# A change to a kernel

A Trainium2 kernel in raw Bass. Each change is traced through the code before it is run; then its result is given, and at the end why.

## The inputs

From the reference program:

~~~python
D_MODEL = 1024
BATCH = 1
SEQ = 256
DEPTH = 1
HEAD_DIM = 64
DIL_GROUPS = ((128, 1), (512, 4), (2048, 16))
N_DIL_GROUPS = 3
DIL_HEADS = 4
MOBA_HEADS = 8
MOBA_BLOCK = 256
MOBA_TOPK = 3
MOBA_Q_CHUNK = 16
N_SELF_HEADS = N_DIL_GROUPS * DIL_HEADS + MOBA_HEADS
REL_BUCKETS = 32
REL_MAX_DIST = 2048
N_MEM = 256
CROSS_HEADS = 4
CROSS_HEAD_DIM = 128
PEER_HEADS = 8
PEER_N_KEYS = 128
PEER_N_EXPERTS = PEER_N_KEYS * PEER_N_KEYS
PEER_KEY_DIM = 256
PEER_TOPK = 16
PEER_TOKEN_CHUNK = 128
RMS_EPS = 1e-6
NEG_INF = -1e30
DIL_WIDTH = N_DIL_GROUPS * 3 * DIL_HEADS * HEAD_DIM
MOBA_WIDTH = 3 * MOBA_HEADS * HEAD_DIM
GATE_WIDTH = 2 * D_MODEL
IN_COLS = DIL_WIDTH + MOBA_WIDTH + GATE_WIDTH
kernel_name = 'hybrid_dilated_moba_peer_layer'
_drawn_inputs = setup_inputs
def setup_inputs(seed: int = 0) -> dict:
    key = jax.random.key(seed)
    ks = jax.random.split(key, 20)
    f32 = jnp.float32
    D = D_MODEL
    def nrm(k, shape, scale):
        return jax.random.normal(k, shape, f32) * scale
    def gain(k, shape):
        return 1.0 + 0.05 * jax.random.normal(k, shape, f32)
    wa = DIL_HEADS * HEAD_DIM
    wb = MOBA_HEADS * HEAD_DIM
    wc = CROSS_HEADS * CROSS_HEAD_DIM
    return {
        'x': nrm(ks[0], (BATCH, SEQ, D), 1.0),
        'mem': nrm(ks[1], (BATCH, N_MEM, D), 1.0),
        'rel_bias': nrm(ks[2], (REL_BUCKETS, N_SELF_HEADS), 0.5),
        'g_mix': gain(ks[3], (DEPTH, D)),
        'w_in': nrm(ks[4], (DEPTH, D, IN_COLS), D ** -0.5),
        'b_gate': nrm(ks[5], (DEPTH, GATE_WIDTH), 0.02),
        'w_branch_a': nrm(ks[6], (DEPTH, wa, D), wa ** -0.5),
        'w_branch_b': nrm(ks[7], (DEPTH, wb, D), wb ** -0.5),
        'w_out': nrm(ks[8], (DEPTH, D, D), D ** -0.5),
        'g_cross': gain(ks[9], (DEPTH, D)),
        'g_mem': gain(ks[10], (DEPTH, D)),
        'w_q_cross': nrm(ks[11], (DEPTH, D, wc), D ** -0.5),
        'w_kv_cross': nrm(ks[12], (DEPTH, D, 2 * wc), D ** -0.5),
        'w_o_cross': nrm(ks[13], (DEPTH, wc, D), wc ** -0.5),
        'g_ffn': gain(ks[14], (DEPTH, D)),
        'w_q_peer': nrm(ks[15], (DEPTH, D, PEER_HEADS * PEER_KEY_DIM), D ** -0.5),
        'peer_sub_keys': nrm(ks[16], (DEPTH, 2, PEER_N_KEYS, PEER_KEY_DIM // 2), (PEER_KEY_DIM // 2) ** -0.5),
        'peer_u': nrm(ks[17], (DEPTH, PEER_N_EXPERTS, D), D ** -0.5),
        'peer_v': nrm(ks[18], (DEPTH, PEER_N_EXPERTS, D), 0.5),
        'g_final': gain(ks[19], (D,)),
    }
def setup_inputs(seed=0):
    import zlib
    import numpy as np
    out = dict(_drawn_inputs(seed))
    spreads = {}
    factors = {'b_gate': 5.849, 'g_cross': 2.932}
    for name, (base, spread) in spreads.items():
        noise = np.random.default_rng([zlib.crc32(name.encode()), seed]).standard_normal(out[name].shape)
        drawn = base * np.exp(spread * noise) if base else spread * noise
        out[name] = jnp.asarray(drawn.astype(out[name].dtype))
    for name, factor in factors.items():
        out[name] = (out[name] * factor).astype(out[name].dtype)
    return out
~~~

## The kernel

This version passes the check below. Parts that the changes do not touch are left out, as marked.

~~~python
from contextlib import ExitStack
import numpy as np
import concourse.bass as bass
from concourse import mybir
ALU = mybir.AluOpType
ACT = mybir.ActivationFunctionType
AX = mybir.AxisListType
F32 = mybir.dt.float32
# ... lines 9 to 14 stand in the diff
TILES = S // P
CHUNKS = D // P
HEAD_DIM = 64
DIL_HEADS, DIL_GROUPS = 4, 3
# ... lines 19 to 21 left out
CROSS_HEADS, CROSS_DIM = 4, 128
PEER_HEADS, PEER_KEYS, TOPK = 8, 128, 16
# ... lines 24 to 43 left out
RAW_RING = 2
SPLIT_RING = 3
RING = 8
GROUP = 2
DIAGS = 4
UNITS = TILES * PEER_HEADS
SLOTS = UNITS * TOPK
GROUPS = SLOTS // GROUP
BUFFERS = 17
SINGLES_FROM = 10
# ... lines 54 to 56 left out
BLOCKS = 20
GATHERED_KEYS = PEER_KEYS - BLOCKS
GATHERED = GATHERED_KEYS * PEER_KEYS
# ... lines 60 to 68 stand in the diff
PICK_STEPS_EARLY, PICK_STEPS_LATE = 4, 3
def over_slots(unit, first, last):
# ... lines 71 to 76 left out
ROUTED_AS = {unit: n for n, unit in enumerate([0] + list(EARLY_ROUTES) + list(LATE_ROUTES))}
# ... lines 78 to 84 left out
for unit, begun in LATE_ROUTES.items():
    for step, at in LATE_STEPS.items():
        ROUTE_AT.setdefault(begun + at, []).append((unit, step))
    RANKS_BEHIND[(begun + 1) // GROUP] = unit
    TOP_BEHIND[(begun + 5) // GROUP] = unit
    ROWS_BEHIND[(begun + 9) // GROUP] = unit
    GATES_AT[begun + 10] = unit
# ... lines 92 to 100 stand in the diff
ONEHOT_AT = {}
GATHER_GATES_BEHIND = {}
# ... lines 103 to 121 stand in the diff
OWN_PLACE = SPLIT_RING
QUERY_UNITS = PEER_HEADS - QUERIES_FIRST
QUERY_SLOTS = QUERY_UNITS * TOPK
BANKS = 4
# ... lines 126 to 129 left out
LOADED_EARLY = {"qkv2": None, "qpeer0": None, "qpeer2": None, "qpeer5": 6, "qpeer6": 7, "qpeer7": 1}
EARLY_BEHIND = {"out1": "qpeer0", "kv0": "qpeer5", "kv1": "qpeer6", "kv2": "qpeer2", "qpeer4": "qpeer7"}
# ... lines 132 to 141 stand in the diff
    for n in range(SLOTS):
        waiting = [b for b in waiting if not GIVEN_FROM.get(b, SLOTS) <= n < BACK.get(b, SLOTS)]
        b = JOINS[n] if n in JOINS else waiting.pop(0)
        waiting.append(b)
# ... lines 146 to 149 left out
BUFFER_OF_SLOT, SLOT_BEFORE = ring_order()
LAST_IN = {b: max(n for n, other in enumerate(BUFFER_OF_SLOT[:BACK.get(b, SLOTS)]) if other == b) for b in GIVEN_FROM}
# ... lines 152 to 163 left out
    before = PANEL_BEFORE.get(name, PANELS[n - SPLIT_RING if n < LAST_SPLIT else n - 1])
# ... lines 165 to 176 left out
def product_order():
    order = []
    def add(name, engine):
        order.append((name, engine))
# ... lines 181 to 225 left out
        for half in range(2):
# ... lines 227 to 250 left out
    for i in range(GROUPS):
        if i - 1 in QUERY_BEHIND:
            add(f"qpeer{QUERY_BEHIND[i - 1]}", "act")
        if i - 3 in QUERY_BEHIND:
            add(f"key_score{QUERY_BEHIND[i - 3]}", "act")
# ... lines 256 to 263 stand in the diff
            add(f"token_gates{GATHER_GATES_BEHIND[i]}", "act")
    return order
PRODUCTS = product_order()
PLACE = {name: n for n, (name, _) in enumerate(PRODUCTS)}
# ... lines 268 to 271 left out
    before = [other for other, _ in PRODUCTS[:PLACE[name]] if BANK_OF[other] == BANK_OF[name]]
# ... lines 273 to 275 left out
def taken_count(name):
    return sum(1 for other, _ in PRODUCTS[:PLACE[name] + 1] if TAKER[other] == TAKER[name])
# ... lines 278 to 283 left out
def build(nc, x_in, mem_in, rel_bias, panels, keys_in, experts, up_in, gain_cols, gain_rows, ident_in,
          onehot_in, mask_in, iota_in, count_in, out):
    with ExitStack() as ctx:
        def sb(name, shape, dt=F32):
            return ctx.enter_context(nc.sbuf_tensor(name, shape, dt))
        def sem(name):
            return ctx.enter_context(nc.semaphore(name))
# ... lines 291 to 298 left out
        late_ring = sb("late_ring", [P, 2 * SPLIT_RING + 2, 2 * D])
        with (nc.sbuf_tensor("h_hi", [P, CHUNKS, S], F32R) as h_hi,
              nc.sbuf_tensor("h_lo", [P, CHUNKS, S], F32R) as h_lo):
# ... lines 302 to 311 stand in the diff
        gains = sb("gains", [P, 48])
        half_b = sb("half_b", [P, 16])
        iota = sb("iota", [P, PAIRS])
# ... lines 315 to 323 stand in the diff
        work = sb("work", [P, TOPK * PAIRS])
        neg_max = sb("neg_max", [P, SOFTMAXES, TILES])
        row_max = sb("row_max", [P, SOFTMAXES, TILES])
        row_sum = sb("row_sum", [P, SOFTMAXES, TILES])
# ... lines 328 to 357 left out
        diag = sb("diag", [P, DIAGS, P])
# ... lines 359 to 365 left out
        def part(at, *shape):
# ... lines 367 to 407 left out
        def slot(n):
            return at_buffer(buffer_of(n))
        low_half, high_half = slice(0, P // 2), slice(P // 2, P)
        crossed = raw[:, (RAW_LOADED.index("qpeer4") + 1) % RAW_RING, 0:D]
# ... lines 412 to 427 stand in the diff
        def expert_lists(first, last):
            return by_lists[:, 1, first * TOPK:last * TOPK]
# ... lines 430 to 461 left out
        ps = ctx.enter_context(nc.psum_tensor("ps", [P, BANKS, 512], F32))
# ... lines 463 to 476 left out
        final_row_in = sem("final_row_in")
        product_ready = sem("product_ready")
        taken = {"act": sem("taken_act"), "dve": sem("taken_dve")}
# ... lines 480 to 517 left out
        first_step = sem("first_step")
        rest_step = sem("rest_step")
        slot_in = [sem(f"slot_in{i}") for i in range(BUFFERS)]
        slot_free = sem("slot_free")
        dots_ready = sem("dots_ready")
        acts_ready = sem("acts_ready")
        diag_ready = sem("diag_ready")
# ... lines 525 to 531 left out
        table_used = sem("table_used")
        count_in_place = sem("count_in_place")
        list_step = sem("list_step")
# ... lines 535 to 537 left out
        blocks_gated = sem("blocks_gated")
        blocks_weighed = sem("blocks_weighed")
        crossed_out = sem("crossed_out")
        crossed_summed = sem("crossed_summed")
# ... lines 542 to 555 left out
        def bank(name):
            return y[:, 0, 0:512] if name in IN_Y else ps[:, BANK_OF[name], :]
        NORM = {"mix": 0, "mem": 1, "cross": 2, "final": 3}
# ... lines 559 to 573 left out
        block = ctx.enter_context(nc.Block())
# ... lines 575 to 640 left out
        def _(pe):
            def begin(name):
                before = product_before(name)
                if before:
                    pe.wait_ge(taken[TAKER[before]], taken_count(before))
                return bank(name)
# ... lines 647 to 719 left out
                def add(weights, moving, k, first=False, last=False):
                    for blk in range(2):
                        at = k * S + blk * P
                        mm = pe.matmul(b[:, blk * S:(blk + 1) * S], weights[:, at:at + P], moving[:, k, :],
                                       start=first and blk == 0, stop=last, skip_group_check=True)
                    return mm
# ... lines 726 to 795 left out
            for branch, first_chunk, chunks in (("A", 0, 2), ("B", 2, 4)):
                for c in range(4):
# ... lines 798 to 800 left out
                    for i in range(2):
                        col = (2 * c + i) * P % width
                        for k in range(chunks):
                            at = k * width + col
# ... lines 805 to 820 left out
            def start_output(t, half):
                cols = slice(half * 512, (half + 1) * 512)
# ... lines 823 to 863 left out
            def cross_output(t):
                for j in range(2):
                    w_high, w_low = panel(f"ocross{j}")
                    dst = y[:, t, j * 512:(j + 1) * 512]
                    for k in range(CROSS_HEADS):
# ... lines 869 to 873 left out
                        cols = slice(k * 512, (k + 1) * 512)
# ... lines 875 to 887 left out
            def first_query_product():
                w_high, w_low = panel("qpeer0")
                b = begin("qpeer0_0")
                def high_part(chunks):
                    for k in chunks:
                        cols = slice(k * S, (k + 1) * S)
# ... lines 894 to 935 left out
            def use_group(t, i):
                pe.wait_ge(diag_ready, i + 1)
                for n in range(i * GROUP, (i + 1) * GROUP):
                    row = slot(n)
                    for half in range(2):
                        at = D + half * 512
                        mm = pe.matmul(y[:, t, half * 512:(half + 1) * 512], diag[:, n % DIAGS, :],
                                       row[:, at:at + 512], start=False, stop=False,
                                       skip_group_check=True)
                    mm.then_inc(slot_free, 1)
# ... lines 946 to 972 left out
            def use_pair(t, i, first):
                pe.wait_ge(diag_ready, i + 1)
                a, b = i * GROUP, i * GROUP + 1
                for half in range(2):
                    cols = slice(half * 512, (half + 1) * 512)
                    down = slice(D + half * 512, D + (half + 1) * 512)
                    for rows in (low_half, high_half):
                        straight = pe.matmul(y[rows, t, cols], diag[rows, a % DIAGS, rows], slot(a)[rows, down],
                                             start=False, stop=False, skip_group_check=True)
                    for rows, to in ((low_half, high_half), (high_half, low_half)):
                        across = pe.matmul(ps[to, half, :], diag[rows, b % DIAGS, rows], slot(b)[rows, down],
# ... lines 984 to 997 stand in the diff
                    b = begin(f"row_turn{t}_{half}")
                    for k in range(4):
                        c = 4 * half + k
                        mm = pe.transpose(b[:, k * P:(k + 1) * P], h_rows[:, t, c * P:(c + 1) * P], ident[:])
                    mm.then_inc(product_ready, 1)
# ... lines 1003 to 1016 stand in the diff
                pe.wait_ge(gate_step, max(gated_count(u) for u in range(*units)))
                pe.transpose(b[:, 0:P], expert_lists(*units), ident[:])
                pe.transpose(b[:, P:2 * P], gate_lists(*units), ident[:]).then_inc(product_ready, 1)
            def token_gates(q):
# ... lines 1021 to 1024 left out
                for j in range(CHUNK):
                    for piece in range(PIECES):
                        mm = pe.matmul(sums[:, :, j], onehots[q % 2][:, :, j],
                                       lists[:, piece, :, q % 2 * CHUNK + j], start=(piece == 0),
                                       stop=(piece == PIECES - 1))
# ... lines 1030 to 1036 stand in the diff
                    mm = pe.matmul(y[:, t, cols], in_block_acts[:, block, t * P:(t + 1) * P], down[:, cols],
                                   start=False, stop=False, skip_group_check=True)
                if t:
                    mm.then_inc(blocks_weighed if block == BLOCKS - 1 else table_used, 1)
            first_of_tile = 0
            last_unit = (UNITS - 1) * TOPK // GROUP
            for i in range(last_unit):
                t = i // (GROUPS // TILES)
                if i == 0:
                    query_product(2, 0)
                    for name in LAST_IN_CROSSED:
                        pe.wait_ge(taken[TAKER[name]], taken_count(name))
                if i == 4:
# ... lines 1050 to 1056 stand in the diff
                if i in (0, 5):
                    query_turn(2, i // 5)
# ... lines 1059 to 1063 left out
                    half_query(QUERY_BEHIND[i - 1], 1)
                if i - 3 in QUERY_BEHIND:
# ... lines 1066 to 1073 stand in the diff
                    token_gates(GATHER_GATES_BEHIND[i])
# ... lines 1075 to 1089 stand in the diff
                                   row[:, at:at + 512], start=False, stop=False, skip_group_check=True)
                    if s == TOPK - 1 and half == 0:
                        mm.then_inc(first_half_summed, 1)
                mm.then_inc(slot_free, 1)
        @block.scalar
        def _(act):
# ... lines 1096 to 1103 left out
            def split_panel(n):
# ... lines 1105 to 1109 left out
                if n >= SPLIT_RING:
                    act.wait_ge(product_ready, PLACE[place_free_behind(n)] + 1)
                nc.scalar.copy(split_parts(n)[0], raw_panel(n)).then_inc(w_hi_ready, 1)
# ... lines 1113 to 1118 left out
            def take(name):
                act.wait_ge(product_ready, PLACE[name] + 1)
                return bank(name)
            def took(instruction):
                instruction.then_inc(taken["act"], 1)
# ... lines 1124 to 1138 left out
            def turned(stage, dst, gain, first=0):
                for c in range(first, 4):
                    b = take(f"turn_{stage}{c}")
                    for k in range(2):
                        i = nc.scalar.activation(dst[:, 2 * c + k, :], b[:, k * S:(k + 1) * S], ACT.Copy,
                                                 scale=gains[:, gain + 2 * c + k:gain + 2 * c + k + 1])
# ... lines 1145 to 1165 left out
            def take_gate(j):
                pace(f"gate{j}")
                b = take(f"gate{j}")
                for k in range(2):
                    at = 2 * j + k
# ... lines 1171 to 1220 left out
            def take_queries(j):
                b = take(f"qcross{j}")
                took(nc.scalar.activation(qcT[:, 2 * j:2 * j + 2, :].rearrange("p a b -> p (a b)"), b, ACT.Copy,
                                          scale=-(CROSS_DIM ** -0.5)))
# ... lines 1225 to 1256 left out
            def rows_square(t, half):
                cols = slice(half * 512, (half + 1) * 512)
# ... lines 1259 to 1286 left out
            def weigh(u, g):
                act.wait_ge(dots_ready, u * (TOPK // GROUP) + (g + 1))
# ... lines 1289 to 1292 left out
                act.wait_ge(acts_ready, u * (TOPK // GROUP) + (g + 1))
                for s in range(g * GROUP, (g + 1) * GROUP):
                    i = nc.scalar.activation(acts[:, s:s + 1], acts[:, s:s + 1], ACT.Copy,
                                             scale=gathered_gates(u)[:, s:s + 1])
                i.then_inc(weights_ready, 1)
                act.wait_ge(weights_ready, u * (TOPK // GROUP) + (g + 1))
                if u or g * GROUP >= DIAGS - GROUP:
                    act.wait_ge(slot_free, u * TOPK + (GROUP * (g + 1) - DIAGS))
                for s in range(g * GROUP, (g + 1) * GROUP):
                    i = nc.scalar.activation(diag[:, s % DIAGS, :], ident[:], ACT.Copy, scale=acts[:, s:s + 1])
                i.then_inc(diag_ready, 1)
# ... lines 1304 to 1336 left out
            rows_root(1)
            expert_softmax(0)
# ... lines 1339 to 1349 stand in the diff
                    took(nc.scalar.copy(rowsT[:, 4 * half:4 * half + 4, t * P:(t + 1) * P],
# ... lines 1351 to 1360 stand in the diff
                nc.scalar.copy(ranked[:, 1, 1, :], ranked_i[:, 1, :]).then_inc(ranks_cast, 1)
            def cast_top(u):
                act.wait_ge(top_ready, ROUTED_AS[u] + 1)
                nc.scalar.copy(top_places[:], top_at[:]).then_inc(top_cast, 1)
                nc.scalar.activation(neg_top[:], top[:, 0:1], ACT.Copy, scale=-1.0).then_inc(top_negated, 1)
                act.wait_ge(top_negated, late_place(u))
            def cast_rows(u):
                act.wait_ge(pick_step, picked_count(u))
                nc.scalar.copy(expert_rows(u), expert_lists(u, u + 1)).then_inc(experts_ready, 1)
            def take_up(j):
                b = take(f"up{j}")
                if j % 4 == 0:
                    act.wait_ge(slot_free, LAST_IN[(14, 10, 12)[j // 4]] + 1)
                took(nc.scalar.activation(in_block_acts[:, 2 * j:2 * j + 2, :].rearrange("p a b -> p (a b)"), b,
                                          ACT.Gelu))
# ... lines 1376 to 1381 stand in the diff
            for i in range((UNITS - 1) * TOPK // GROUP):
                weigh(i // (TOPK // GROUP), i % (TOPK // GROUP))
# ... lines 1384 to 1410 left out
                if i in TAKE_UP_BEHIND:
                    take_up(TAKE_UP_BEHIND[i])
# ... lines 1413 to 1426 stand in the diff
            act.wait_ge(first_half_summed, 1)
            nc.scalar.activation(last_squares[:, 0:512], y[:, 1, 0:512], ACT.Square, scale=D ** -0.5,
                                 accum_out=half_sq[:, 0:1]).then_inc(half_sq_ready, 1)
            act.wait_ge(slot_free, UNITS * TOPK)
# ... lines 1431 to 1443 left out
        def _(dve):
            def take(name):
                dve.wait_ge(product_ready, PLACE[name] + 1)
                return bank(name)
            def took(instruction):
                instruction.then_inc(taken["dve"], 1)
            split = [0]
            def split_panel(n):
                dve.wait_ge(w_hi_ready, n + 1)
                high, low = split_parts(n)
                nc.vector.tensor_tensor(low, raw_panel(n), high.bitcast(F32), ALU.subtract).then_inc(w_lo_ready, 1)
# ... lines 1455 to 1487 left out
            nc.vector.tensor_scalar(half_b[:], gains[:, 32:48], 0.5, None, ALU.mult).then_inc(half_b_ready, 1)
# ... lines 1489 to 1647 left out
            def route_step_of(u, k):
# ... lines 1649 to 1676 left out
                elif k == 6:
# ... lines 1678 to 1681 left out
                    at = 0
# ... lines 1683 to 1775 left out
            def route_others():
# ... lines 1777 to 1796 left out
                nc.vector.tensor_scalar(neg_top[:], top[:, 0:1], -1.0, None, ALU.mult).then_inc(rest_step, 1)
# ... lines 1798 to 1809 left out
            def gate_weights(u):
                if u == 1:
                    nc.vector.tensor_copy(expert_lists(0, 1), expert_f[:])
                done = 3 * ROUTED_AS[u]
                dve.wait_ge(top_exp_ready, ROUTED_AS[u] + 1)
                nc.vector.reciprocal(top_inv[:], top_sum[:]).then_inc(gate_step, 1)
                dve.wait_ge(gate_step, done + 1)
                nc.vector.tensor_scalar(gate_lists(u, u + 1), top_exp[:], top_inv[:, 0:1], None, ALU.mult
                                        ).then_inc(gate_step, 1)
                dve.wait_ge(gate_step, done + 2)
# ... lines 1820 to 1824 left out
            def dot(n):
# ... lines 1826 to 1828 left out
                if n >= len(FIRST_BUFFERS) + 2 and not stepped and not single_before:
                    if s % GROUP:
                        dve.wait_ge(dots_ready, n // GROUP)
                    else:
                        dve.wait_ge(first_dots, n // GROUP)
                dve.wait_ge(slot_in[buffer_of(n)], landed_count(n))
                row = slot(n)[:, 0:D]
# ... lines 1836 to 1848 left out
            def lay_block_rows():
                nc.vector.tensor_scalar(block_rows,
                                        count_row[:, 0:BLOCKS].unsqueeze(2).to_broadcast([P, BLOCKS, LISTED]),
                                        float(GATHERED_KEYS), None, ALU.add).then_inc(count_step, 1)
                dve.wait_ge(count_step, 2)
            def take_lists(t):
# ... lines 1855 to 1880 stand in the diff
                elif q == 0:
                    dve.wait_ge(slot_free, LAST_IN[11] + 1)
                tokens = slice(q * CHUNK, (q + 1) * CHUNK)
                nc.vector.tensor_tensor(onehots[q % 2], counts[:],
                                        column_of[:, tokens].unsqueeze(1).to_broadcast([P, PEER_KEYS, CHUNK]),
                                        ALU.is_equal).then_inc(onehot_ready, 1)
            def listed_gates(q):
# ... lines 1888 to 1892 left out
                if k >= 2:
                    dve.wait_ge(product_ready, PLACE[f"token_gates{2 * k - 3}"] + 1)
                tokens = slice(k * LISTED, (k + 1) * LISTED)
                shape = [P, BLOCKS, LISTED]
                nc.vector.tensor_tensor(in_block, block_rows,
                                        row_of[:, tokens].unsqueeze(1).to_broadcast(shape), ALU.is_equal
                                        ).then_inc(onehot_step, 1)
                dve.wait_ge(onehot_step, k + 1)
# ... lines 1901 to 1910 stand in the diff
                dve.wait_ge(slot_free, (UNITS - 1) * TOPK + s - DIAGS + 1)
                nc.vector.tensor_scalar(diag[:, s % DIAGS, :], ident[:], acts[:, s:s + 1],
                                        gathered_gates(UNITS - 1)[:, s:s + 1], ALU.mult, ALU.mult
                                        ).then_inc(last_diag, 1)
# ... lines 1915 to 1922 left out
            def list_last_rows():
                choice_step(UNITS - 1, 0)
                for half in range(2):
                    nc.vector.tensor_scalar(last_rows_f[:, half, :], expert_lists(UNITS - 1, UNITS)[:, TOPK - HALVED:], 2.0,
                                            float(half), ALU.mult, ALU.add).then_inc(last_rows_step, 1)
# ... lines 1928 to 1938 stand in the diff
                for half in range(2):
                    cols = slice(half * 512, (half + 1) * 512)
                    nc.vector.scalar_tensor_tensor(x[:, t, cols], y[:, t, cols], rstd[:, n, t:t + 1],
                                                   g_final_row[:, cols], ALU.mult, ALU.mult
                                                   ).then_inc(final_ready, 1)
            for n in range((UNITS - 1) * TOPK):
# ... lines 1945 to 1955 left out
                if n in WEIGHTS_AT:
                    weigh_acts(WEIGHTS_AT[n])
                if n in ONEHOT_AT:
                    listed_gates(ONEHOT_AT[n])
# ... lines 1960 to 1972 stand in the diff
                                    ).then_inc(first_sq_ready, 1)
            nc.vector.tensor_tensor(gained, y[:, 1, 0:512], g_final_row[:, 0:512], ALU.mult
# ... lines 1975 to 1978 left out
            nc.vector.scalar_tensor_tensor(x[:, 1, 512:D], y[:, 1, 512:D], rstd[:, n, 1:2], g_final_row[:, 512:D],
                                           ALU.mult, ALU.mult).then_inc(final_ready, 1)
        @block.gpsimd
        def _(pool):
# ... lines 1983 to 1995 left out
            for j in range(8):
                pool.wait_ge(taken["act"], taken_count(f"gate{j}"))
                g = gate_pair(j)
                nc.gpsimd.tensor_scalar(g, g, 0.5, 0.5, ALU.mult, ALU.add).then_inc(gates_ready, 1)
            for c in range(4):
                pool.wait_ge(taken["dve"], taken_count(f"branchB{c}"))
# ... lines 2002 to 2009 left out
            for i in range(2):
                pool.wait_ge(taken["act"], taken_count(f"cross_o{i}_1"))
# ... lines 2012 to 2022 left out
            for n in range(SLOTS - HALVED):
# ... lines 2024 to 2029 left out
                if n == OWN_PLACE_OVER:
                    pool.wait_ge(product_ready, PLACE["ocross1_1"] + 1)
                if n == FIRST_BUFFERS.index(10):
                    pool.wait_ge(product_ready, PLACE["qpeer0_1"] + 1)
# ... lines 2034 to 2043 stand in the diff
                if SLOT_BEFORE[n] is not None:
                    wait_apart(pool, slot_free, SLOT_BEFORE[n] + 1)
# ... lines 2046 to 2054 left out
            for i in range(HALVED):
                n = SLOTS - HALVED + i
                wait_apart(pool, slot_free, SLOT_BEFORE[n] + 1)
# ... lines 2058 to 2086 left out
def shape_constants():
# ... lines 2088 to 2090 left out
    for at in range(LINE):
# ... lines 2092 to 2095 left out
        for head in range(SELF_HEADS):
            group = head // DIL_HEADS
# ... lines 2098 to 2101 left out
    return np.eye(P, dtype=np.float32), onehot, mask, iota, np.arange(PEER_KEYS, dtype=np.float32)[None]
# ... lines 2103 to 2105 left out
def kernel(**inputs):
# ... lines 2107 to 2119 left out
    up = a["peer_u"][0][GATHERED:].reshape(BLOCKS, P, CHUNKS, P).transpose(0, 3, 2, 1).reshape(BLOCKS, P, D)
# ... lines 2121 to 2136 left out
~~~

## The check

Each version is built for the chip and then run in the instruction-level simulator with its race detector on. The run must end, and the outputs must be finite and agree with the reference within bounds. A version can fail by a data race, a semaphore race, a deadlock, NaN or inf, wrong values, a read of memory that it has not written, or a refusal by the build. The simulator fills memory that was never written with NaN and refuses most reads of bytes that still belong to an earlier tile.

## Change 1, to the kernel above

~~~diff
--- before.py
+++ after.py
@@ -9,6 +9,7 @@
 F32R = mybir.dt.float32r
 U32 = mybir.dt.uint32
 BF16 = mybir.dt.bfloat16
+F16 = mybir.dt.float16
 P = 128
 D = 1024
 S = 256
@@ -60,9 +61,10 @@
 CHUNK = 16
 LISTED = 2 * CHUNK
 TOKEN_CHUNKS = S // CHUNK
-PIECES = 3
+PIECES = 2
 SUMS = 3
 TO_WHOLE = 1.5 * 2 ** 23
+GATE_SCALE = 2.0 ** 14
 ROUTE_STEPS = 15
 WAITING_STEPS = (2, 3, 4, 7, 8, 9, 10, 13, 14)
 RANK_STEPS_EARLY, RANK_STEPS_LATE = 9, 8
@@ -92,9 +94,14 @@
 LAST_ROWS_AT = LATE_ROUTES[UNITS - 1] + 12
 TURN_BEHIND = {7: 0, 9: 1}
 TAKE_TURN_BEHIND = {8: 0, 10: 1}
-UP_FROM = 36
-UP_BEHIND = {UP_FROM + b: b for b in range(BLOCKS)}
-TAKE_UP_BEHIND = {UP_FROM + 2 * j + 2: j for j in range(BLOCKS // 2)}
+UP_FROM, UP_TO = 36, 60
+UP_PARTS = 2
+UP_BEHIND, TAKE_UP_BEHIND = {}, {}
+for n in range(UP_PARTS * BLOCKS):
+    group = UP_FROM + n * (UP_TO - UP_FROM) // (UP_PARTS * BLOCKS)
+    UP_BEHIND.setdefault(group, []).append((n // UP_PARTS, n % UP_PARTS))
+    if n % (2 * UP_PARTS) == 2 * UP_PARTS - 1:
+        TAKE_UP_BEHIND[group + 1] = n // (2 * UP_PARTS)
 LISTS_BEHIND = {46: 0, 61: 1}
 LISTS_AT = {97: 0, 127: 1}
 COUNT_AT = 90
@@ -103,19 +110,19 @@
 TAKE_GATES_BEHIND = {}
 WEIGHTS_AT = {}
 for q in range(TOKEN_CHUNKS):
-    begun = 112 + 4 * q
+    begun = 118 + 4 * q
     ONEHOT_AT[begun] = q
     GATHER_GATES_BEHIND[(begun + 2) // GROUP] = q
     TAKE_GATES_BEHIND[(begun + 2) // GROUP + 1] = q
-    if q % 2:
-        WEIGHTS_AT[begun + 8] = q // 2
-DOWN_FROM, DOWN_TO = 92, 115
+    WEIGHTS_AT[begun + 7] = q
+DOWN_FROM, DOWN_TO = 94, 117
 DOWN_BEHIND = {}
 for b in range(BLOCKS):
     for t in range(TILES):
         group = DOWN_FROM + (TILES * b + t) * (DOWN_TO - DOWN_FROM) // (TILES * BLOCKS)
         DOWN_BEHIND.setdefault(group, []).append((b, t))
-FINISHED_BEHIND, FINISHED_AT = 117, 238
+SQUARED_BEHIND = 118
+PLAIN_LAST = 2
 PLAIN_GROUPS = (PEER_HEADS * TOPK // GROUP,)
 QUERY_BEHIND = {10: 3, 15: 4, 20: 5, 25: 6, 32: 7}
 LAST_SPLIT = PANELS.index("qpeer2")
@@ -132,10 +139,10 @@
 RAW_LOADED = [name for name in PANELS if name not in LOADED_EARLY]
 FIRST_BUFFERS = [0, 5, 8, 2, 3, 4, 9, 10, 11, 12]
 PRODUCT_BUFFER = 13
-JOINS = {22: 14, 24: 15, 58: 6, 67: 7, 79: 1, 190: 11, 196: 16}
-JOINED_BEHIND = {190: "token_gates15"}
-GIVEN_FROM = {15: 67, 14: 70, 10: 85, 11: 97, 12: 100}
-BACK = {JOINS[n]: n for n in (190, 196)}
+JOINS = {22: 14, 24: 15, 58: 6, 67: 7, 79: 1, 134: 16, 194: 11}
+JOINED_BEHIND = {134: f"up{BLOCKS // 2 - 1}", 194: f"token_gates{TOKEN_CHUNKS - 1}"}
+GIVEN_FROM = {15: 67, 14: 70, 10: 86, 11: 102, 12: 104}
+BACK = {JOINS[n]: n for n in JOINED_BEHIND}
 def ring_order():
     waiting, user = list(FIRST_BUFFERS), {}
     buffers, before = [], []
@@ -256,8 +263,9 @@
         if i in TURN_BEHIND:
             for half in range(2):
                 add(f"row_turn{TURN_BEHIND[i]}_{half}", "act")
-        if i in UP_BEHIND and UP_BEHIND[i] % 2:
-            add(f"up{UP_BEHIND[i] // 2}", "act")
+        for b, part in UP_BEHIND.get(i, ()):
+            if b % 2 and part == UP_PARTS - 1:
+                add(f"up{b // 2}", "act")
         if i in LISTS_BEHIND:
             add(f"lists{LISTS_BEHIND[i]}", "dve")
         if i in GATHER_GATES_BEHIND:
@@ -302,10 +310,9 @@
             pass
         with nc.sbuf_tensor("rowsT", [P, CHUNKS, S], F32) as rowsT:
             pass
-        gate_sums = sb("gate_sums", [P, SUMS, BLOCKS, LISTED])
-        sb("behind_sums", [P, CHUNKS * S - SUMS * LISTED * BLOCKS])
-        counts = sb("counts", [P, PEER_KEYS, CHUNK], BF16)
-        gates_even = sb("gates_even", [P, PIECES, BLOCKS, LISTED], BF16)
+        sb("in_rowsT", [P, CHUNKS * S])
+        counts = sb("counts", [P, PEER_KEYS, CHUNK], F16)
+        gates_even = sb("gates_even", [P, PIECES, BLOCKS, LISTED], F16)
         used = PEER_KEYS * CHUNK // 2 + PIECES * BLOCKS * LISTED // 2
         sb("behind_counts", [P, CHUNKS * S - used])
         ident = sb("ident", [P, P])
@@ -315,9 +322,9 @@
         keysT = sb("keysT", [P, 2, PEER_KEYS])
         with nc.sbuf_tensor("qpT", [P, 2, 2, S], F32) as qpT:
             pass
-        row_of = sb("row_of", [P, S], BF16)
-        column_of = sb("column_of", [P, S], BF16)
-        gate_piece = sb("gate_piece", [P, PIECES, S], BF16)
+        row_of = sb("row_of", [P, S], F16)
+        column_of = sb("column_of", [P, S], F16)
+        gate_piece = sb("gate_piece", [P, PIECES, S], F16)
         gate_rest = sb("gate_rest", [P, P])
         count_row = sb("count_row", [P, PEER_KEYS])
         sb("behind_queries", [P, P])
@@ -412,16 +419,17 @@
         behind_gain = raw[:, RAW_LOADED.index("qpeer4") % RAW_RING, D:2 * D]
         behind_crossed = raw[:, (RAW_LOADED.index("qpeer4") + 1) % RAW_RING, D:2 * D]
         part_of_list = BLOCKS * LISTED // 2
-        gates_odd = behind_gain[:, 0:PIECES * part_of_list].bitcast(BF16).rearrange(
+        gates_odd = behind_gain[:, 0:PIECES * part_of_list].bitcast(F16).rearrange(
             "p (a b t) -> p a b t", a=PIECES, b=BLOCKS)
-        in_block, block_rows = (behind_crossed[:, at:at + part_of_list].bitcast(BF16).rearrange(
+        in_block, block_rows = (behind_crossed[:, at:at + part_of_list].bitcast(F16).rearrange(
             "p (b t) -> p b t", b=BLOCKS) for at in (0, part_of_list))
         given = late_ring[:, 0:2 * SPLIT_RING, :].rearrange("p a b -> p (a b)")
         products_at = LATE[PRODUCT_BUFFER - RING] * PANEL
         products = [given[:, products_at + i * D:products_at + (i + 1) * D] for i in range(2)]
         in_block_acts = given[:, 0:BLOCKS * S].rearrange("p (b t) -> p b t", b=BLOCKS)
-        onehots = [given[:, at:at + PEER_KEYS * CHUNK // 2].bitcast(BF16).rearrange("p (e t) -> p e t", e=PEER_KEYS)
+        onehots = [given[:, at:at + PEER_KEYS * CHUNK // 2].bitcast(F16).rearrange("p (e t) -> p e t", e=PEER_KEYS)
                    for at in (8 * D, 9 * D)]
+        gate_sums = given[:, 5 * D:5 * D + SUMS * CHUNK * BLOCKS].rearrange("p (s b t) -> p s b t", s=SUMS, b=BLOCKS)
         tables = [x[:, 0, :], x[:, 1, :]] + [given[:, at:at + D] for at in (6 * D, 7 * D)]
         last_squares, gained = given[:, 5 * D:6 * D], given[:, 6 * D:6 * D + 512]
         by_lists = scores.rearrange("p (u c) -> p u c", u=UNITS)
@@ -984,14 +992,22 @@
                                            start=first, stop=False, skip_group_check=True)
                 straight.then_inc(slot_free, 1)
                 across.then_inc(slot_free, 1)
-            def sum_crossed(t):
-                pe.wait_ge(crossed_out, t + 1)
-                for half in range(2):
+            def sum_crossed(t, halves):
+                for half in halves:
+                    pe.wait_ge(crossed_out, 2 * t + half + 1)
                     cols = slice(half * 512, (half + 1) * 512)
                     for rows, to in ((low_half, high_half), (high_half, low_half)):
                         mm = pe.matmul(y[to, t, cols], ident[rows, rows], crossed[rows, cols],
                                        start=False, stop=False, skip_group_check=True)
                 mm.then_inc(crossed_summed, 1)
+            def use_alone(t, n, at):
+                row = slot(n)
+                for rows, to in ((low_half, high_half), (high_half, low_half)):
+                    straight = pe.matmul(y[rows, t, 0:512], at[rows, rows], row[rows, D:D + 512],
+                                         start=False, stop=False, skip_group_check=True)
+                    across = pe.matmul(ps[to, 1, :], at[rows, rows], row[rows, D + 512:2 * D],
+                                       start=False, stop=False, skip_group_check=True)
+                return straight, across
             def row_turn(t):
                 pe.wait_ge(h_rows_ready, t + 1)
                 for half in range(2):
@@ -1003,14 +1019,16 @@
             def table(j):
                 pe.wait_ge(table_in[j % len(tables)], 16 * (j // len(tables) + 1))
                 return tables[j % len(tables)]
-            def up_product(block):
+            def up_product(block, part_of_it):
                 name = f"up{block // 2}"
-                b = bank(name) if block % 2 else begin(name)
+                b = bank(name) if block % 2 or part_of_it else begin(name)
                 up = table(block)
-                for k in range(CHUNKS):
+                chunks = CHUNKS // UP_PARTS
+                for k in range(part_of_it * chunks, (part_of_it + 1) * chunks):
                     mm = pe.matmul(b[:, block % 2 * S:(block % 2 + 1) * S], up[:, k * P:(k + 1) * P], rowsT[:, k, :],
                                    start=(k == 0), stop=(k == CHUNKS - 1))
-                mm.then_inc(product_ready if block % 2 else table_used, 1)
+                if part_of_it == UP_PARTS - 1:
+                    mm.then_inc(product_ready if block % 2 else table_used, 1)
             def turn_lists(t):
                 b = begin(f"lists{t}")
                 units = (t * PEER_HEADS, (t + 1) * PEER_HEADS)
@@ -1030,7 +1048,7 @@
                 mm.then_inc(product_ready, 1)
             def weigh_block(block, t):
                 if block == 0:
-                    pe.wait_ge(blocks_gated, TOKEN_CHUNKS // 2)
+                    pe.wait_ge(blocks_gated, TOKEN_CHUNKS)
                 down = table(BLOCKS + block)
                 for half in range(2):
                     cols = slice(half * 512, (half + 1) * 512)
@@ -1050,7 +1068,7 @@
                     query_product(2, 1)
                 if i in PLAIN_GROUPS:
                     use_group(t, i)
-                    pe.wait_ge(crossed_out, 1)
+                    pe.wait_ge(crossed_out, 2)
                     first_of_tile = i + 1
                 else:
                     use_pair(t, i, i == first_of_tile)
@@ -1066,8 +1084,8 @@
                     key_score(QUERY_BEHIND[i - 3])
                 if i in TURN_BEHIND:
                     row_turn(TURN_BEHIND[i])
-                if i in UP_BEHIND:
-                    up_product(UP_BEHIND[i])
+                for block, part_of_it in UP_BEHIND.get(i, ()):
+                    up_product(block, part_of_it)
                 if i in LISTS_BEHIND:
                     turn_lists(LISTS_BEHIND[i])
                 if i in GATHER_GATES_BEHIND:
@@ -1075,15 +1093,25 @@
                 for block, tile in DOWN_BEHIND.get(i, ()):
                     weigh_block(block, tile)
                 if i == first_of_tile + 1 and t:
-                    sum_crossed(0)
+                    sum_crossed(0, range(2))
             for g in range(SINGLES_FROM // GROUP):
-                use_pair(1, last_unit + g, False)
-            sum_crossed(1)
+                pe.wait_ge(diag_ready, last_unit + g + 1)
+                for n in range((last_unit + g) * GROUP, (last_unit + g + 1) * GROUP):
+                    straight, across = use_alone(1, n, diag[:, n % DIAGS, :])
+                    across.then_inc(slot_free, 1)
+                if g == 2:
+                    sum_crossed(1, [0])
             for s in range(SINGLES_FROM, TOPK):
                 pe.wait_ge(last_diag, s - SINGLES_FROM + 1)
                 if s >= TOPK - HALVED:
                     pe.wait_ge(last_down_in[s - (TOPK - HALVED)], 16)
                 row = slot((UNITS - 1) * TOPK + s)
+                if s < TOPK - PLAIN_LAST:
+                    straight, across = use_alone(1, (UNITS - 1) * TOPK + s, diag[:, s % DIAGS, :])
+                    across.then_inc(slot_free, 1)
+                    continue
+                if s == TOPK - 1:
+                    sum_crossed(1, [1])
                 for half in range(2):
                     at = D + half * 512
                     mm = pe.matmul(y[:, 1, half * 512:(half + 1) * 512], diag[:, s % DIAGS, :],
@@ -1339,11 +1367,11 @@
             for take_step in (take_query_tile, take_turned_query, take_scores_tile):
                 for h in range(2):
                     take_step(h, 1)
-            def take_crossed(t):
-                act.wait_ge(slot_free, (UNITS - 1) * TOPK + SINGLES_FROM if t else PEER_HEADS * TOPK)
+            def take_crossed(t, half, used):
+                act.wait_ge(slot_free, used)
                 if t:
                     act.wait_ge(crossed_summed, t)
-                nc.scalar.copy(crossed, ps[:, 0:2, :].rearrange("p a b -> p (a b)")).then_inc(crossed_out, 1)
+                nc.scalar.copy(crossed[:, half * 512:(half + 1) * 512], ps[:, half, :]).then_inc(crossed_out, 1)
             def take_row_turn(t):
                 for half in range(2):
                     b = take(f"row_turn{t}_{half}")
@@ -1351,10 +1379,12 @@
                                         b.rearrange("p (k c) -> p k c", k=4)))
             def take_gates(q):
                 b = take(f"token_gates{q}")
-                if q >= 2 * SUMS:
-                    act.wait_ge(blocks_gated, q // 2 - SUMS + 1)
-                took(nc.scalar.copy(gate_sums[:, q // 2 % SUMS, :, q % 2 * CHUNK:(q % 2 + 1) * CHUNK],
-                                    b[:, 0:CHUNK * BLOCKS].rearrange("p (b t) -> p b t", b=BLOCKS)))
+                if q == 0:
+                    act.wait_ge(slot_free, LAST_IN[12] + 1)
+                if q >= SUMS:
+                    act.wait_ge(blocks_gated, q - SUMS + 1)
+                took(nc.scalar.activation(gate_sums[:, q % SUMS], b[:, 0:CHUNK * BLOCKS].rearrange(
+                    "p (b t) -> p b t", b=BLOCKS), ACT.Copy, scale=1.0 / GATE_SCALE))
             def cast_ranks(u):
                 act.wait_ge(route_step, ranked_count(u))
                 nc.scalar.activation(ranked[:, 1, 0, :], ranked_i[:, 0, :], ACT.Copy, scale=float(PEER_KEYS))
@@ -1376,6 +1406,7 @@
             def final_squares(t):
                 nc.scalar.activation(x[:, t, :], y[:, t, :], ACT.Square,
                                      accum_out=sumsq[:, NORM["final"], t:t + 1]).then_inc(sumsq_ready, 1)
+            def final_root(t):
                 act.wait_ge(meansq_ready, NORM["final"] + t + 1)
                 nc.scalar.activation(root[:, NORM["final"], t:t + 1], meansq[:, NORM["final"], t:t + 1],
                                      ACT.Sqrt).then_inc(root_ready, 1)
@@ -1413,14 +1444,20 @@
                 if i in TAKE_GATES_BEHIND:
                     take_gates(TAKE_GATES_BEHIND[i])
                 if i == PEER_HEADS * TOPK // GROUP:
-                    take_crossed(0)
-                if i == FINISHED_BEHIND:
+                    for half in range(2):
+                        take_crossed(0, half, PEER_HEADS * TOPK)
+                if i == SQUARED_BEHIND:
                     act.wait_ge(blocks_weighed, 1)
                     final_squares(0)
             for g in range(SINGLES_FROM // GROUP):
                 weigh(UNITS - 1, g)
-            take_crossed(1)
+                if g == 0:
+                    final_root(0)
+                if g == 2:
+                    take_crossed(1, 0, (UNITS - 1) * TOPK)
             for s in range(SINGLES_FROM, TOPK):
+                if s == TOPK - 1:
+                    take_crossed(1, 1, UNITS * TOPK - PLAIN_LAST)
                 act.wait_ge(last_dot, s - SINGLES_FROM + 1)
                 nc.scalar.activation(acts[:, s:s + 1], dots[:, s:s + 1], ACT.Gelu).then_inc(last_act, 1)
             load_sqrt_table()
@@ -1855,26 +1892,19 @@
                 b = take(f"lists{t}")
                 picked, weight = b[:, 0:P], b[:, P:2 * P]
                 cols = slice(t * P, (t + 1) * P)
-                done = 6 * t
+                done = 3 * t
                 nc.vector.tensor_scalar(gate_rest[:], picked, 1.0 / PEER_KEYS, 0.5 / PEER_KEYS - 0.5, ALU.mult, ALU.add
                                         ).then_inc(list_step, 1)
-                nc.vector.tensor_copy(gate_piece[:, 0, cols], weight)
+                nc.vector.tensor_scalar(gate_piece[:, 0, cols], weight, GATE_SCALE, None, ALU.mult)
                 dve.wait_ge(list_step, done + 1)
                 nc.vector.tensor_scalar(row_of[:, cols], gate_rest[:], TO_WHOLE, TO_WHOLE, ALU.add, ALU.subtract
                                         ).then_inc(list_step, 1)
                 dve.wait_ge(list_step, done + 2)
-                nc.vector.tensor_tensor(gate_rest[:], weight, gate_piece[:, 0, cols], ALU.subtract
-                                        ).then_inc(list_step, 1)
+                nc.vector.scalar_tensor_tensor(gate_piece[:, 1, cols], weight, GATE_SCALE, gate_piece[:, 0, cols],
+                                               ALU.mult, ALU.subtract).then_inc(list_step, 1)
                 took(nc.vector.scalar_tensor_tensor(column_of[:, cols], row_of[:, cols], -float(PEER_KEYS), picked,
                                                     ALU.mult, ALU.add))
                 dve.wait_ge(list_step, done + 3)
-                nc.vector.tensor_copy(gate_piece[:, 1, cols], gate_rest[:]).then_inc(list_step, 1)
-                dve.wait_ge(list_step, done + 4)
-                nc.vector.tensor_tensor(gate_rest[:], gate_rest[:], gate_piece[:, 1, cols], ALU.subtract
-                                        ).then_inc(list_step, 1)
-                dve.wait_ge(list_step, done + 5)
-                nc.vector.tensor_copy(gate_piece[:, 2, cols], gate_rest[:]).then_inc(list_step, 1)
-                dve.wait_ge(list_step, done + 6)
             def onehot(q):
                 if q >= 2:
                     dve.wait_ge(product_ready, PLACE[f"token_gates{q - 2}"] + 1)
@@ -1901,10 +1931,10 @@
                 shape = [P, PIECES, BLOCKS, LISTED]
                 nc.vector.tensor_tensor((gates_even, gates_odd)[k % 2][:], in_block.unsqueeze(1).to_broadcast(shape),
                                         gate_piece[:, :, tokens].unsqueeze(2).to_broadcast(shape), ALU.mult)
-            def weigh_acts(k):
-                dve.wait_ge(taken["act"], taken_count(f"token_gates{2 * k + 1}"))
-                part_of_acts = in_block_acts[:, :, k * LISTED:(k + 1) * LISTED]
-                nc.vector.tensor_tensor(part_of_acts, part_of_acts, gate_sums[:, k % SUMS], ALU.mult
+            def weigh_acts(q):
+                dve.wait_ge(taken["act"], taken_count(f"token_gates{q}"))
+                part_of_acts = in_block_acts[:, :, q * CHUNK:(q + 1) * CHUNK]
+                nc.vector.tensor_tensor(part_of_acts, part_of_acts, gate_sums[:, q % SUMS], ALU.mult
                                         ).then_inc(blocks_gated, 1)
             def last_weight_diag(s):
                 dve.wait_ge(last_act, s - SINGLES_FROM + 1)
@@ -1928,11 +1958,13 @@
                 dve.wait_ge(last_rows_step, 2)
                 nc.vector.tensor_copy(last_rows[:].rearrange("p a b -> p (a b)"),
                                       last_rows_f[:].rearrange("p a b -> p (a b)")).then_inc(last_rows_ready, 1)
-            def finish(t):
+            def final_mean(t):
                 n = NORM["final"]
                 dve.wait_ge(sumsq_ready, TILES * n + t + 1)
                 nc.vector.tensor_scalar(meansq[:, n, t:t + 1], sumsq[:, n, t:t + 1], 1.0 / D, EPS, ALU.mult, ALU.add
                                         ).then_inc(meansq_ready, 1)
+            def finish(t):
+                n = NORM["final"]
                 dve.wait_ge(root_ready, n + t + 1)
                 nc.vector.reciprocal(rstd[:, n, t:t + 1], root[:, n, t:t + 1]).then_inc(rstd_ready, 1)
                 dve.wait_ge(rstd_ready, n + t + 1)
@@ -1960,13 +1992,16 @@
                     onehot(ONEHOT_AT[n])
                 if n == LAST_ROWS_AT:
                     list_last_rows()
-                if n == FINISHED_AT:
-                    dve.wait_ge(final_row_in, 16)
-                    finish(0)
+            dve.wait_ge(final_row_in, 16)
             for s in range(TOPK):
                 dot((UNITS - 1) * TOPK + s)
-                if s >= SINGLES_FROM:
-                    last_weight_diag(s)
+                if s == 0:
+                    final_mean(0)
+                if s == 4:
+                    finish(0)
+                if s > SINGLES_FROM:
+                    last_weight_diag(s - 1)
+            last_weight_diag(TOPK - 1)
             n = NORM["final"]
             dve.wait_ge(half_sq_ready, 1)
             nc.vector.tensor_scalar(half_sq[:, 2:3], half_sq[:, 0:1], EPS, None, ALU.add
@@ -2034,10 +2069,7 @@
                 if n == FIRST_BUFFERS.index(12):
                     pool.wait_ge(product_ready, PLACE["qpeer1_1"] + 1)
                 if n in BACK.values():
-                    if n in JOINED_BEHIND:
-                        pool.wait_ge(product_ready, PLACE[JOINED_BEHIND[n]] + 1)
-                    else:
-                        pool.wait_ge(blocks_gated, TOKEN_CHUNKS // 2)
+                    pool.wait_ge(product_ready, PLACE[JOINED_BEHIND[n]] + 1)
                 elif n in JOINS:
                     over = [name for name in LOADED_EARLY if LOADED_EARLY[name] == JOINS[n]]
                     pool.wait_ge(product_ready, PLACE[over[0] if over else "qpeer2_1"] + 1)
~~~

### Trace

1. The hunks in order.
 - F16 is added. PIECES goes from 3 to 2 and GATE_SCALE is new.
 - Up products are cut into two parts over groups 36 to 59. Token gates begin at 118+4q, weights at +7, down blocks over groups 94 to 116. SQUARED_BEHIND is 118 and PLAIN_LAST is 2.
 - JOINS puts buffer 16 at slot 134 and buffer 11 at slot 194. GIVEN_FROM shifts, and product_order follows the parts.
 - SBUF: `in_rowsT` replaces `gate_sums` plus `behind_sums`. `counts`, `gates_even`, `row_of`, `column_of` and `gate_piece` become F16, two of them shorter. `gate_sums` moves to `given` at 5D.
 - PE: `sum_crossed` by halves, `use_alone`, two-part `up_product`, blocks_gated 16, new tail loops.
 - ACT: `take_crossed` by halves, scaled `take_gates`, `final_squares` apart from `final_root`.
 - DVE: shorter `take_lists`, `weigh_acts` per q, `final_mean` and `finish` in the last unit, last diags one slot later.
 - Pool: both returned buffers wait on product_ready.

2. Up schedule. n=0 gives group 36, n=19 gives 36+11=47, n=39 gives 36+23=59. Takes fall at 38, 41, 43, 46, 48, 50, 53, 55, 58, 60, all distinct. Block 2b+1 part 1 completes pair b, matching `b % 2 and part == UP_PARTS - 1`. Is a bank lost when up4 begins at group 45 (n=16) while lists0 is issued at 46? `begin` waits for the earlier taker of its bank, and completions stay in list order: up3 at 45, lists0 at 46, up4 at 47. The BANK_OF lines are left out. For a wait on up3, ACT takes it after weigh(46), which needs slot_free 90, already reached by PE group 44. No cycle there.

3. Token gates. For q=0, DVE builds the onehot at n=118, PE uses it at group 60, ACT takes at 61 (dots through 123), and DVE weighs at 125. For q=15 these are 178, 90, 91 and 185. `take_gates` waits for blocks_gated q-2, produced by weigh_acts(q-3) at 113+4q, before ACT's turn. PE's wait for 16 at group 94 is met from n=185. Closed.

4. `gate_sums` occupies 3*16*20=960 floats from 5D=5120, so it ends at 6080, below the tables at 6144. `in_block_acts` ends at 20*256=5120. The region is the upper half of buffer 12's panel, which take_up guards with `LAST_IN` of 12, and `take_gates(0)` waits for `LAST_IN[12] + 1`. Closed.

5. Numbers of the pieces. 2^14 times a softmax weight is at most 16384, finite in fp16. The second piece subtracts the first before rounding and the scale is divided out in `take_gates`. Rows and columns are integers up to 127. `take_lists` increments list_step three times and `done = 3 * t` agrees. Closed.

6. Crossed sums. crossed_out is 1, 2 for tile 0 and 3, 4 for tile 1, and PE waits for 2*t+half+1. ACT's copy of bank 0 waits for slot_free 240, and `use_alone` writes only `ps[to, 1, :]` afterwards. The copy of bank 1 waits for 254, which slots 240 to 253 supply. Slot 254 is plain and writes y only. ACT has issued activation 14 before that wait, so slot 254's diag does not depend on it. No deadlock.

7. Row tiles. `sum_crossed(1, [0])` writes y[high] from low rows just after `use_alone` wrote y[high] from high rows, and its crossed_out wait no longer covers slots 240 to 245. The Trainium skill, "PSUM — Partial Sum Buffer", says different row tiles must not write one bank and quadrant at once. The same question arises for the next group's straight product, gated only by diag_ready. This is a possible conflict that depends on timing.

8. Tail. `final_mean(0)` needs the squares ACT made behind group 118. ACT's weigh(15, 0) needs dot 241, which DVE issues after final_mean without needing ACT's root. `finish(0)` at s=4 follows final_root(0), behind weigh(15, 0). Closed.

9. SBUF over rowsT: rowsT is 8*256=2048 floats and `in_rowsT` is 2048, so the overlay keeps its size. The second overlay is 1024 + 640 = `used` 1664, padded to 2048. Closed.

10. SBUF over qpT. `qpT` is `[P, 2, 2, S]` F32, 1024 floats or 4096 bytes per partition. It is released by `pass`, and the tensors after it are laid on its bytes. Before: row_of 512 + column_of 512 + gate_piece 3*256*2=1536 + gate_rest 512 + count_row 512 + behind_queries 512 = 4096, exact. After: 512 + 512 + 1024 + 512 + 512 + 512 = 3584. Is the missing 512 padded elsewhere? `sb("behind_queries", [P, P])` is unchanged, and the next line is `work = sb("work", [P, TOPK * PAIRS])`.

11. Following it: `work` now begins 3584 bytes into qpT, so its first 128 floats are qpT[:, 1, 1, 128:256]. The name and the former exact total show that the padding kept later tensors off the queries. qpT holds query values that PE reads for key scores. Queries 3 to 7 are made behind groups 10 to 32 and their key scores two groups later.

12. Can an existing wait order the two? The lines that write qpT and work are left out. From its shape, `work` is routing scratch over TOPK*PAIRS candidates, and early routes run on DVE while later queries are in progress. The printed waits pass scores forward for a unit's routing. None holds DVE's scratch writes until PE has finished with the next head's queries, since no version needed that while the buffers were disjoint. A DVE write of work[:, 0:128] then meets an ACT write or PE read of the qpT tail with nothing between them. Engines are independent unless a semaphore orders them, as "Trainium Architecture — The Big Picture" states.

13. Weighing. The shortened overlay is fixed in the layout and acts during the query phase, ahead of the possible row-tile conflict of step 7. Its first form should be an unordered access between DVE and ACT or PE; wrong key scores would follow from the same overlap. The remaining doubt is the left-out use of `work`. The forecast is a data race.

Verdict before the run: it fails with a data race (chance of passing: 13 in 100).

### Result

The version failed with a data race.

~~~text
RaceCondition: Single-core race (core 0)
WRITE(qpT) without proper synchronization with prior op READ(work) which is DVE instruction #251, but this WRITE is only synchronized with DVE instructions through #235.
Prior Instruction I-7358 : DVE TensorReduce wait:S[first_step]>=9 out=[dt.float32@expert_f_set:[[16, 128], [1, 8]]] in=[dt.float32@work_set:[[800, 128], [50, 8], [1, 20]]] op=AluOpType.add axis=AxisListType.X  update:S[first_step]++1
Current Instruction I-5407 : ACT TensorCopy wait:S[product_ready]>=129 out=[dt.float32@qpT_set+640:[[1024, 128], [256, 2], [1, 128]]] in=[dt.float32@ps_set:[[2048, 128], [1, 256]]]  update:S[taken_act]++1
~~~

## Trying a fix

Steps 10 to 12 found this: `behind_queries` was not lengthened. The message's DVE #251 reads eight rows of `work` from its start; the ACT copy writes `qpT` elements 640 to 767 and 896 to 1023. Elements 896 to 1023 are the first 128 of `work`.

~~~diff
--- before.py
+++ after.py
@@ -328,5 +328,5 @@
         gate_rest = sb("gate_rest", [P, P])
         count_row = sb("count_row", [P, PEER_KEYS])
-        sb("behind_queries", [P, P])
+        sb("behind_queries", [P, 2 * P])
         work = sb("work", [P, TOPK * PAIRS])
         neg_max = sb("neg_max", [P, SOFTMAXES, TILES])
~~~

The overlay becomes 512 + 512 + 1024 + 512 + 512 + 1024 = 4096 bytes per partition, exactly `qpT`, so `work` begins behind the queries again. The other two overlays already keep their former totals, so the SBUF total returns to that of the passing version and should fit. What remains is a fault this race hid, chiefly the row-tile writes of step 7 or the rescheduled buffers 11 and 16; their printed waits look sufficient, so a pass is likely. Chance of passing: 86 in 100.

The patched version failed with a data race.

~~~text
PsumBankConflict: PSUM bank conflict (core 0): PE WRITE(y) and the earlier PE WRITE(y) both use PSUM bank 6, partitions 64-95, and nothing orders them: the earlier instruction is PE instruction #4058 and engine PE is only synchronized with PE instructions through #4043. PSUM collision: two Tensor Engine matmuls from different row tiles (stationary operands at SBUF partitions 64 and 0, tiling mode 64x64) write the same PSUM bank quadrant (partitions 64-127 and 64-127) without ordering. The PE array runs different row tiles of one tiling mode concurrently; on trn2 this is NRT error 1004 (PSUM_COLLISION) at 4 or more fp32 columns per matmul and silently wrong sums at 1-2 columns. Order the two with a semaphore wait, or put them on different banks. (neuron-cc's scheduler fences such pairs, in a pass concourse does not run; Tile serializes the accesses to each PSUM bank.)
[cut]
~~~

### A second try, on top of the first

The first try's cause was right and its fault is gone; the conflict of step 7, which it hid, now shows. The message, cut at its end, names two writes of `y` in bank 6. Group `g == 2` starts on diags for which ACT awaited `slot_free` 242, covering PE through slot 241. At four matmuls a slot, #4043 closes slot 241 and #4058 is slot 245's `straight` from the high rows. `sum_crossed(1, [0])` then writes those partitions from the low rows; `crossed_out` 3 adds no later wait. The line `sum_crossed(1, [0])` set it off. Slot 246 would meet the sum likewise, its diag covering only `slot_free` 244. Waits on both sides keep the early half; the later half already has `slot_free` 254 behind `crossed_out` and full-array matmuls after it.

~~~diff
--- before.py
+++ after.py
@@ -1101,5 +1101,7 @@
                     across.then_inc(slot_free, 1)
                 if g == 2:
+                    pe.wait_ge(slot_free, (last_unit + g + 1) * GROUP)
                     sum_crossed(1, [0])
+                    pe.wait_ge(crossed_summed, 2)
             for s in range(SINGLES_FROM, TOPK):
                 pe.wait_ge(last_diag, s - SINGLES_FROM + 1)
~~~

The first wait asks for (120 + 3) * 2 = 246, which slot 245 supplies. The second asks for 2: tile 0's sum gives the first increment and this half the second. PE has issued every counted increment before each wait, so neither can deadlock. Later increments come after the waits on PE, so no semaphore race should arise. The half summed before slot 255 is ordered as it stands. A further hidden fault remains the risk, but a pass is likely. Chance of passing: 87 in 100.

The patched version passed the check.

Passed in the simulator; the patched version was not run on a chip. It cures the first fault by parting the bytes and the second with real order, and it keeps the early half sum. It gives up overlap: PE drains slots 244 and 245 before that sum, and finishes the sum before slot 246. The first forecast's "their printed waits look sufficient" is false of step 7's writes, as its own run showed. Neither wait was tried alone: the message bears out the first, and the need for the second rests on the printed code.

## Why change 1 failed

Bytes shared by two engines, at least one of which writes them, need a semaphore order, by the race message and the Trainium skill, "Trainium Architecture — The Big Picture". Before the change, disjoint bytes protected the queries: the overlay filled its 4096 bytes exactly. The longer filler needs no wait.

The second rule is that products from different row tiles of one tiling mode may not write one PSUM bank and quadrant without an order between them. It comes from the conflict message and from the Trainium skill, "PSUM — Partial Sum Buffer". Before the change, `sum_crossed(1)` stood behind `crossed_out`, for which ACT had awaited all of the unit's paired slots, and only full-array products followed it.

A chip would be exposed to the first fault too: ACT could replace values of `work` before DVE sums them into `expert_f`. To the second, in products of 512 columns such as these, it answers with the collision error 1004, by the message. Neither harm was run.

The trace in hindsight. The forecast of a data race was right. Steps 10 and 11 decided it: the overlay's total and the place where `work` begins hold.

Step 11 is false in "their key scores two groups later": `if i - 3 in QUERY_BEHIND` gives three groups.

Step 12 rested on left-out lines and a guess. The run settles that no sufficient order exists for its pair, a DVE read of `work` before an ACT write of `qpT`; step 12 named a DVE write.

Step 7's possible conflict was real, and the run after the first try showed it. "No longer covers slots 240 to 245" goes too far: ACT copies only after `weigh` of group 2, which awaits `slot_free` 242, so slots 240 and 241 are covered. It also does not depend on timing for the check, which asks for an order.

To carry over. When a constant or dtype change shrinks a tensor laid over a released buffer, add up every tensor in that overlay in bytes and check that its filler still reaches the old end; otherwise the next allocation may slide onto bytes still in use. When a sum into PSUM is moved between products of other row tiles that write its bank and quadrant, look for an order, such as a wait, on both sides of it.
